# Recurrent block, sparse attention and two feed-forward layers with RMS norms

A Trainium2 kernel in Tile, and a series of changes to it. Each change is traced through the code, then its result is given.

The kernel carries 512 tokens, held as eight [128, 512] tiles `x`, through a gated linear recurrence, a feed-forward layer, sparse attention and a second feed-forward layer, each fed by an RMS norm and added back to `x`. Weights arrive in the order of the list that `plan` builds: `w()` keeps the loads of three tiles issued, its own and the next two, `_split` turns each raw tile into a high and a low F32R part, and `mm3` multiplies them in three matmuls. The squares of `x` are gathered in `ssum`, with GpSimd gathering the first few of the initial ones in `ssum2`; `norm_finish` sums them over partitions with matmuls against a column of ones, and `norm_spread` writes the broadcast factor `rbc`. Tiles of one name share that tag's slots, and a slot passes on only after every access of its holder. Semaphore waits between engines and DMAs are derived from the tracked reads and writes of each tile.

## The inputs

The reference program's inputs, by name, type and shape:

~~~text
x: float32 [1, 512, 1024]
lru_norm_g: float32 [1, 1024]
lru_w_in: float32 [1, 1024, 2560]
lru_conv_w: float32 [1, 4, 1280]
lru_conv_b: float32 [1, 1280]
lru_gate_w: float32 [1, 2, 10, 128, 128]
lru_gate_b: float32 [1, 2, 1280]
lru_a_param: float32 [1, 1280]
lru_w_out: float32 [1, 1280, 1024]
nsa_norm_g: float32 [1, 1024]
nsa_w_in: float32 [1, 1024, 2608]
nsa_cmp_pos: float32 [1, 2, 32, 64]
nsa_cmp_w1: float32 [1, 2, 2048, 256]
nsa_cmp_b1: float32 [1, 2, 256]
nsa_cmp_w2: float32 [1, 2, 256, 64]
nsa_w_out: float32 [1, 1024, 1024]
ffn_norm_g: float32 [2, 1024]
ffn_w_in: float32 [2, 1024, 6144]
ffn_conv_w: float32 [2, 3, 3072]
ffn_conv_b: float32 [2, 3072]
ffn_w_out: float32 [2, 3072, 1024]
final_norm_g: float32 [1024]
~~~

## The kernel

This version passes the check below. Parts that the changes do not touch are left out, as marked.

~~~python
from contextlib import ExitStack
import numpy as np
import concourse.bass as bass
import concourse.bacc as bacc
import concourse.tile as tile
from concourse import mybir
from concourse.bass_utils import run_bass_kernel_spmd
F32 = mybir.dt.float32
F32R = mybir.dt.float32r
AF = mybir.ActivationFunctionType
ALU = mybir.AluOpType
AX = mybir.AxisListType
NEG = -1e30
NT = 512
KD = 8
NB = 10
NF = 24
DMA = 3
WARM = 10
KG = 4
NP = 10
ORD = (3, 0, 2, 1)
BASE = 10
HP = 100
KA, DEF = 8, 5
FILL = ((-.1, .2), (.2, .5), (.66, .8), (.8, 1.), (1., 1.18), (1.18, 1.36), (1.36, 1.54), (1.68, 1.8),
        (1.8, 2.), (2., 2.25), (2.66, 2.8)) + ((2.3, 2.45), (2.45, 2.6)) + tuple(
            (2.8 + .19 * m, 2.99 + .19 * m) for m in range(6))
SLOPE = [2.0 ** (-0.5 * (h + 1)) for h in range(16)]
P_LRUG, P_NSAG, P_FFNG, P_FING = 0, 8, 16, 32
P_CW, P_CB, P_GB, P_AP = 40, 80, 90, 110
P_FW, P_FB = 120, 264
P_B1, P_POS = 312, 316
P_END = 380
C_ID, C_D, C_DC, C_SC, C_ROW, C_ONE, C_SL = 0, 128, 640, 768, 776, 777, 778
C_END = 794
def constants():
    c = np.zeros((128, C_END), np.float32)
    p = np.arange(128)[:, None]
    c[:, C_ID:C_ID + 128] = np.eye(128)
    d = np.arange(512)[None] - 384 - p
    c[:, C_D:C_D + 512] = np.where(d <= 0, d, NEG)
    for i in range(4):
        t = 128 * i + p
        j = np.arange(32)[None]
        dd = np.where((16 * j + 31 <= t) & (j < 31), 16 * j + 15.5 - t, NEG)
        c[:, C_DC + 32 * i:C_DC + 32 * i + 32] = dd
# ... lines 48 to 50 left out
    c[:, C_ROW] = np.arange(128) >= 31
    c[:, C_ONE] = 1.0
    c[:, C_SL:C_SL + 16] = SLOPE
    return c
class Trunk:
    def __init__(self, ctx, tc, a, stages):
        self.ctx, self.tc, self.a, self.stages = ctx, tc, a, stages
        self.nc = tc.nc
        nc = self.nc
        self.T, self.V, self.S, self.G = nc.tensor, nc.vector, nc.scalar, nc.gpsimd
        ep = lambda **k: ctx.enter_context(tc.tile_pool(**k))
        self.cp = ep(name="cp", bufs=1)
        self.wp = ep(name="wp", bufs=2)
        self.np_ = ep(name="np", bufs=2)
    def plan(self):
        a, w = self.a, []
        nsa = (0, 0)
        if "lru" in self.stages:
            gw = lambda n: (a["lru_gate"][n], 256, True)
            for n in range(NB):
                w.append((a["lru_in"][n], 1024, True))
                w.append((a["lru_in"][NB + n], 1024, True))
                if n > 1:
                    w.append(gw(n - 1))
                if n == 1:
                    w.append(gw(0))
            oa = [(a["lru_oa"][m], 128 * KA, True) for m in range(KD)]
            ob = [(a["lru_ob"][m], 128 * (NB - KA), True) for m in range(KD)]
            w += [gw(NB - 1)] + oa[:DEF] + ob[:DEF]
            for m in range(DEF, KD):
                w += [oa[m], ob[m]]
        for l in range(2):
            if l == 1 and "nsa" in self.stages:
                n0 = len(w)
                w += self.nsa_plan()
                nsa = (n0, len(w) + DMA)
            if f"ffn{l}" in self.stages:
                for f in range(NF):
                    w.append((a["ffn_in"][l, f], 1024, True))
                    w.append((a["ffn_in"][l, NF + f], 1024, True))
                for m in range(KD):
                    for c in range(3):
                        w.append((a["ffn_out"][l, m, c], 1024, True))
        self.ws, self.wi, self.wd, self.wsp = w, 0, 0, 0
        self.wraw, self.wt = {}, {}
        self.wx_in = lambda i: not nsa[0] <= i < nsa[1]
        self.spl = 2
    def wtile(self, i, dt, name):
        if i % 3 == 2 and self.wx_in(i):
            return self.wx.tile([128, 1024], dt, name=name + "x")
        return self.wp.tile([128, 1024], dt, name=name)
    def _dma(self, i):
        src, n, sp = self.ws[i]
        raw = self.wtile(i, F32, "wraw")
        self.wraw[i] = raw
        if i > 0:
            self.nc.sync.dma_start(raw[:, :n], src)
    def _split(self, i):
        src, n, sp = self.ws[i]
        raw = self.wraw.pop(i)
        hi = self.wtile(i, F32R, "whi")
        lo = self.wtile(i, F32R, "wlo")
        for c in ([slice(0, n // 2), slice(n // 2, n)] if i == 0 else [slice(0, n)]):
            self.S.activation(hi[:, c], raw[:, c], AF.Copy)
            self.V.tensor_sub(lo[:, c], raw[:, c], hi[:, c].bitcast(F32))
        self.wt[i] = (hi, lo)
    def w(self):
        i = self.wi
        self.wi += 1
        while self.wd < min(i + DMA, len(self.ws)):
            self._dma(self.wd)
            self.wd += 1
        while self.wsp < min(i + 1 + self.spl, len(self.ws)):
            with self.tc.high_priority(offset=HP):
                self._split(self.wsp)
            self.wsp += 1
        return self.wt.pop(i)
    def mm3(self, ps, wh, wl, xh, xl, first, last):
        mm = self.T.matmul
        mm(ps, wh, xh, start=first, stop=False)
        mm(ps, wh, xl, start=False, stop=False)
        mm(ps, wl, xh, start=False, stop=last)
    def proj(self, ps, w, xs, ks, nk=KD, M=128, off=0):
        hi, lo = w
        for j, k in enumerate(ks):
            xh, xl = xs[k]
            sl = slice(j * M, (j + 1) * M)
            self.mm3(ps, hi[:, sl], lo[:, sl], xh, xl, k == 0, k == nk - 1)
    def tact(self, out, in_, func, **k):
        ins = self.S.activation(out, in_, func, **k)
        ins = getattr(ins, "ins", ins)
        grp = {AF.Tanh: AF.Sigmoid}.get(func, func)
        if grp == self.tgrp:
            deps = [] if self.manual else self.tins[:1]
        else:
            deps, self.tins, self.tgrp = self.tins, [], grp
        for d in deps:
            self.tc.add_manual_dep(ins, d, mybir.DependencyInfo(
                mybir.DependencyClass.NoSync, mybir.DependencyReason.DATA), reason="table order")
        self.tins.append(ins.name)
    def norm_begin(self, gcol):
        self.gcol = gcol
        self.ssum = self.np_.tile([128, NT], F32, name="ssum", bufs=1)
        self.xs = [None] * KD
    def norm_add(self, k, split=True):
        if split:
            self.norm_split(k)
        self.norm_sq(k, k == 0)
    def norm_split(self, k):
        x = self.x[k]
        g = self.prm[:, self.gcol + k:self.gcol + k + 1]
        xh = self.cp.tile([128, NT], F32R, name=f"xh{k}")
        xl = self.cp.tile([128, NT], F32R, name=f"xl{k}")
        self.S.activation(xh, x, AF.Copy, scale=g)
        self.V.scalar_tensor_tensor(xl, x, g, xh.bitcast(F32), op0=ALU.mult, op1=ALU.subtract)
        self.xs[k] = (xh, xl)
    def norm_sq(self, k, first):
        x = self.x[k]
        if first:
            self.S.activation(self.ssum, x, AF.Square)
        else:
            sq = self.np_.tile([128, NT], F32, name="sq")
            self.S.activation(sq, x, AF.Square)
            self.V.tensor_add(self.ssum, self.ssum, sq)
    def norm_finish(self, newps):
        T, V = self.T, self.V
        ps = newps()
        parts = [self.ssum] + ([self.ssum2] if self.ssum2 is not None else [])
        self.ssum2 = None
        for t in range(4):
            for j, s in enumerate(parts):
                T.matmul(ps[:, t:t + 1], s[:, 128 * t:128 * t + 128], self.cst[:, C_ONE:C_ONE + 1],
                         start=(j == 0), stop=(j == len(parts) - 1))
        v = self.np_.tile([128, 4], F32, name="nv", bufs=1)
        V.tensor_scalar(v, ps[:, :4], 1.0 / 1024.0, 1e-6, op0=ALU.mult, op1=ALU.add)
        self.rtok = self.np_.tile([128, 4], F32, name="rtok", bufs=1)
        self.G.tensor_tensor(self.rtok, v, self.mhalf, op=ALU.pow)
    def norm_spread(self, newps):
        T = self.T
        ps = newps()
        for t in range(4):
            T.matmul(ps[:, 128 * t:128 * t + 128], self.rtok[:, t:t + 1].to_broadcast([128, 128]),
                     self.ident, start=True, stop=True)
        self.rbc = self.np_.tile([128, NT], F32, name="rbc", bufs=1)
        self.S.activation(self.rbc, ps, AF.Copy)
    def start(self):
        nc, a = self.nc, self.a
        self.prm = self.cp.tile([128, P_END], F32, name="prm")
        self.cst = self.cp.tile([128, C_END], F32, name="cst")
        self.x = [self.cp.tile([128, NT], F32, name=f"x{k}") for k in range(KD)]
        self.plan()
        self.tins, self.tgrp, self.manual = [], None, False
        self.mhalf = self.cp.tile([128, 4], F32, name="mhalf")
        self.V.memset(self.mhalf, -0.5)
        warm = self.cp.tile([128, 4], F32, name="warm")
        self.S.activation(warm, self.mhalf, AF.Copy)
        self._dma(0)
        src, n, _ = self.ws[0]
        h0, h1 = slice(0, n // 2), slice(n // 2, n)
        nc.scalar.dma_start(self.prm[:, :P_CW], a["prm"][:, :P_CW])
        nc.sync.dma_start(self.wraw[0][:, h0], src[:, h0])
        for k in range(KD):
            nc.sync.dma_start(self.x[k], a["x"][k])
            if k == 1:
                nc.sync.dma_start(self.wraw[0][:, h1], src[:, h1])
            if k == 4:
                self._dma(1)
                self.wd = 2
        nc.scalar.dma_start(self.cst, a["cst"])
        nc.scalar.dma_start(self.prm[:, P_CW:], a["prm"][:, P_CW:])
        self.ident = self.cst[:, C_ID:C_ID + 128]
    def warm_up(self, n):
        z = self.np_.tile([128, NT], F32R, name="ssum", bufs=1)
        self.V.memset(z.bitcast(F32), 0.0)
        with self.tc.tile_pool(name="warm_ps", bufs=1, space=bass.MemoryType.PSUM) as p:
            ps = p.tile([128, NT], F32, name="warm")
            for _ in range(n):
                self.T.matmul(ps, z[:, :128], z, start=True, stop=True)
    def run(self):
        wx = ExitStack()
        extra = lambda: wx.enter_context(self.tc.tile_pool(name="wx", bufs=1))
        self.wx = extra()
        self.warm_up(WARM)
        self.start()
        st = self.stages
        g0 = {"lru": P_LRUG, "ffn0": P_FFNG, "nsa": P_NSAG, "ffn1": P_FFNG + 8}
        seq = [s for s in ("lru", "ffn0", "nsa", "ffn1") if s in st]
        self.norm_begin(g0[seq[0]])
        self.ssum2 = self.np_.tile([128, NT], F32, name="rbc", bufs=1)
        for k in range(KD):
            self.norm_split(k)
            if k < KG:
                sq = self.ssum2 if k == 0 else self.np_.tile([128, NT], F32, name="sq")
                self.G.tensor_mul(sq, self.x[k], self.x[k])
                if k > 0:
                    self.G.tensor_add(self.ssum2, self.ssum2, sq)
            else:
                self.norm_sq(k, k == KG)
            if k in (0, 4):
                self._split(self.wsp)
                self.wsp += 1
        for s, nx in zip(seq, seq[1:] + [None]):
            self.next_g = g0[nx] if nx else P_FING
            self.next_split = nx is not None
            if s == "lru":
                self.lru()
            elif s == "nsa":
                wx.close()
                self.spl = 1
                self.nsa()
                self.wx = extra()
                self.spl = 2
            else:
                self.ffn(int(s[-1]))
        if self.next_split or seq[-1][:3] != "ffn":
            with self.tc.tile_pool(name="fin_ps", bufs=2, space=bass.MemoryType.PSUM) as fp:
                for _ in self.final(slice(0, NT), lambda: fp.tile([128, NT], F32, name="acc")):
                    pass
        wx.close()
    def resid(self, m, ps, last=True):
        self.V.tensor_add(self.x[m], ps, self.x[m])
        if last:
            if m == 0:
                self.norm_begin(self.next_g)
            self.norm_add(m, self.next_split)
    def final(self, ts, newps, sq=None):
        T, V, prm = self.T, self.V, self.prm
        n = (ts.stop - ts.start) // 128
        parts = [self.ssum[:, ts]] + ([sq] if sq is not None else [])
        ps = newps()
        for t in range(n):
            for j, p in enumerate(parts):
                T.matmul(ps[:, t:t + 1], p[:, 128 * t:128 * t + 128], self.cst[:, C_ONE:C_ONE + 1],
                         start=(j == 0), stop=(j == len(parts) - 1))
        v = self.np_.tile([128, 4], F32, name="fv")
        V.tensor_scalar(v[:, :n], ps[:, :n], 1.0 / 1024.0, 1e-6, op0=ALU.mult, op1=ALU.add)
        rt = self.np_.tile([128, 4], F32, name="frt")
        self.G.tensor_tensor(rt[:, :n], v[:, :n], self.mhalf[:, :n], op=ALU.pow)
        yield
        ps = newps()
        for t in range(n):
            T.matmul(ps[:, 128 * t:128 * t + 128], rt[:, t:t + 1].to_broadcast([128, 128]),
                     self.ident, start=True, stop=True)
        for k in range(KD):
            x = self.x[k][:, ts]
            if "raw" not in self.stages:
                V.scalar_tensor_tensor(x, x, prm[:, P_FING + k:P_FING + k + 1], ps[:, :128 * n],
                                       op0=ALU.mult, op1=ALU.mult)
            (self.nc.scalar if k % 2 else self.nc.sync).dma_start(self.a["out"][k][:, ts], x)
    def lru(self):
        S, V, G, T, prm = self.S, self.V, self.G, self.T, self.prm
        with ExitStack() as s:
            hp = s.enter_context(self.tc.tile_pool(name="lru_h", bufs=1))
            p = s.enter_context(self.tc.tile_pool(name="lru_t", bufs=2))
            acc = s.enter_context(self.tc.tile_pool(name="lru_ps", bufs=6, space=bass.MemoryType.PSUM))
            col = lambda c: prm[:, c:c + 1]
            newacc = lambda: acc.tile([128, NT], F32, name="acc")
            py, px, pg = {}, {}, {}
            y, xc, xcs, r, ig, u, sq = {}, {}, {}, {}, {}, {}, {}
            hy = {}
            def project(d, n):
                d[n] = acc.tile([128, NT], F32, name="acc")
                self.proj(d[n], self.w(), self.xs, range(KD))
            def yev(n):
                y[n] = hp.tile([128, NT], F32R, name=f"hh{n}").bitcast(F32)
                V.tensor_mul(y[n], py[n], self.rbc)
            def conv(n):
                xr = p.tile([128, NT], F32, name="xr")
                V.tensor_mul(xr, px[n], self.rbc)
                xc[n] = p.tile([128, NT], F32, name="xc", bufs=3)
                S.activation(xc[n], xr, AF.Identity, scale=col(P_CW + 30 + n), bias=col(P_CB + n))
                for k in (2, 1, 0):
                    d = 3 - k
                    V.scalar_tensor_tensor(xc[n][:, d:], xr[:, :NT - d], col(P_CW + 10 * k + n),
                                           xc[n][:, d:], op0=ALU.mult, op1=ALU.add)
                ch = p.tile([128, NT], F32R, name="ch")
                cl = p.tile([128, NT], F32R, name="cl")
                S.activation(ch, xc[n], AF.Copy)
                V.tensor_sub(cl, xc[n], ch.bitcast(F32))
                xcs[n] = (ch, cl)
            def gate_mm(n):
                hi, lo = self.w()
                pg[n] = []
                for j in range(2):
                    ps = acc.tile([128, NT], F32, name="pg", bufs=2)
                    sl = slice(128 * j, 128 * j + 128)
                    self.mm3(ps, hi[:, sl], lo[:, sl], *xcs[n], True, True)
                    pg[n].append(ps)
            def gate_act(n):
                r[n] = hp.tile([128, NT], F32R, name=f"hl{n}").bitcast(F32)
                ig[n] = p.tile([128, NT], F32, name="ig", bufs=6)
                self.tact(r[n], pg[n][0], AF.Sigmoid, bias=col(P_GB + n))
                self.tact(ig[n], pg[n][1], AF.Sigmoid, bias=col(P_GB + 10 + n))
                u[n] = p.tile([128, NT], F32, name="u", bufs=6)
                self.tact(u[n], r[n], AF.Tanh, scale=self.sp[:, 0, n:n + 1])
                G.tensor_mul(ig[n], ig[n], xc[n])
            def exps(ns):
                for n in ns:
                    self.tact(r[n], r[n], AF.Exp, scale=self.sp[:, 1, n:n + 1])
            def sqrts(ns):
                for n in ns:
                    sq[n] = p.tile([128, NT], F32, name="sqr", bufs=5)
                    self.tact(sq[n], u[n], AF.Sqrt)
            def gelus(ns):
                for n in ns:
                    self.tact(y[n], y[n], AF.Gelu_apprx_tanh)
            def back1(n):
                V.scalar_tensor_tensor(u[n], r[n], 1.0, u[n], op0=ALU.add, op1=ALU.mult)
                S.activation(r[n], u[n], AF.Copy, scale=-1.0, bias=1.0)
                V.tensor_mul(ig[n], ig[n], sq[n])
            def back2(n):
                V.scalar_tensor_tensor(ig[n], r[n], 1.0, ig[n], op0=ALU.add, op1=ALU.mult)
                V.tensor_tensor_scan(u[n], r[n], ig[n], 0.0, op0=ALU.mult, op1=ALU.add)
                G.tensor_mul(u[n], u[n], y[n])
            def back3(n):
                hh = hp.tile([128, NT], F32R, name=f"hh{n}")
                hl = hp.tile([128, NT], F32R, name=f"hl{n}")
                S.activation(hh, u[n], AF.Copy)
                V.tensor_sub(hl, u[n], hh.bitcast(F32))
                hy[n] = (hh, hl)
            groups = [[n, n + 1] for n in range(0, NB, 2)]
            late = []
            def at(d, *fs):
                while len(late) <= d:
                    late.append([])
                late[d] += fs
            def tick():
                if late:
                    for f in late.pop(0):
                        f()
            def burst(ns):
                at(0, lambda: exps(ns))
                at(1, lambda: sqrts(ns))
                at(2, lambda: gelus(ns))
                for j, n in enumerate(ns):
                    at(2 + j, lambda n=n: back1(n))
                    at(3 + j, lambda n=n: back2(n))
                    at(4 + j, lambda n=n: back3(n))
            last = {g[-1]: g for g in groups}
            for n in range(NB):
                if n != 1:
                    project(py, n)
                if n > 0:
                    conv(n - 1)
                if n > 1:
# ... lines 396 to 398 left out
                tick()
                project(px, n)
                if n > 0:
                    gate_mm(n - 1)
                if n == 0:
                    self.norm_finish(newacc)
                    project(py, 1)
                    self.norm_spread(newacc)
                    self.sp = self.softplus(hp)
                yev(n)
                tick()
            def outp(ps, ks):
                hi, lo = self.w()
                for j, k in enumerate(ks):
                    sl = slice(j * 128, j * 128 + 128)
                    self.mm3(ps, hi[:, sl], lo[:, sl], *hy[k], k == 0, k == NB - 1)
            conv(NB - 1)
            gate_act(NB - 2)
# ... lines 417 to 426 left out
            for m in range(DEF):
                po[m] = acc.tile([128, NT], F32, name="acc")
# ... lines 429 to 432 left out
            for m in range(DEF, KD):
                po[m] = acc.tile([128, NT], F32, name="acc")
# ... lines 435 to 437 left out
    def softplus(self, hp):
        V, S = self.V, self.S
        t = lambda nm: hp.tile([128, NB], F32, name="sp_" + nm)
        z, nz, mx, ab, ex = t("z"), t("nz"), t("mx"), t("ab"), t("ex")
        V.tensor_scalar(z, self.prm[:, P_AP:P_AP + NB], -1.0, None, op0=ALU.mult)
        V.tensor_scalar(mx, z, 0.0, None, op0=ALU.max)
        V.scalar_tensor_tensor(ab, z, -1.0, z, op0=ALU.mult, op1=ALU.max)
        self.tact(ex, ab, AF.Exp, scale=-1.0)
        d, q, q2, po = t("d"), t("q"), t("q2"), t("po")
        V.tensor_scalar(d, ex, 2.0, None, op0=ALU.add)
        V.reciprocal(d, d)
        V.tensor_mul(q, ex, d)
        V.tensor_mul(q2, q, q)
        V.tensor_scalar(po, q2, 2.0 / 17.0, 2.0 / 15.0, op0=ALU.mult, op1=ALU.add)
        for k in (13, 11, 9, 7, 5, 3, 1):
            V.tensor_mul(po, po, q2)
            V.tensor_scalar(po, po, 2.0 / k, None, op0=ALU.add)
        V.tensor_mul(po, po, q)
        V.tensor_add(po, po, mx)
        sp = hp.tile([128, 2, NB], F32, name="sp")
        V.tensor_scalar(sp[:, 0], po, 4.0, None, op0=ALU.mult)
        V.tensor_scalar(sp[:, 1], po, -8.0, None, op0=ALU.mult)
        return sp
    def ffn(self, l):
        S, V, prm = self.S, self.V, self.prm
        col = lambda c: prm[:, c:c + 1]
        with ExitStack() as s:
            hp = s.enter_context(self.tc.tile_pool(name=f"ffn_h{l}", bufs=1))
            p = s.enter_context(self.tc.tile_pool(name=f"ffn_t{l}", bufs=2))
            acc = s.enter_context(self.tc.tile_pool(name=f"ffn_ps{l}", bufs=8, space=bass.MemoryType.PSUM))
            h = []
            for f in range(NF):
                pa = acc.tile([128, NT], F32, name="acc")
                self.proj(pa, self.w(), self.xs, range(KD))
                newacc = lambda: acc.tile([128, NT], F32, name="acc")
                if f == 0:
                    self.norm_finish(newacc)
                pb = acc.tile([128, NT], F32, name="acc")
                self.proj(pb, self.w(), self.xs, range(KD))
                if f == 0:
                    self.norm_spread(newacc)
                ar = p.tile([128, NT], F32, name="ar")
                V.tensor_mul(ar, pa, self.rbc)
                t = p.tile([128, NT], F32, name="t")
                c = P_FW + 72 * l + f
# ... lines 483 to 488 left out
                b = p.tile([128, NT], F32, name="b")
                V.tensor_mul(b, pb, self.rbc)
                V.tensor_mul(b, b, t)
                hh = hp.tile([128, NT], F32R, name=f"fh{f}")
                hl = hp.tile([128, NT], F32R, name=f"fl{f}")
                S.activation(hh, b, AF.Copy)
                V.tensor_sub(hl, b, hh.bitcast(F32))
                h.append((hh, hl))
            for m in range(KD if self.next_split else KD - 1):
                ps = newacc()
                for c in range(3):
                    self.proj(ps, self.w(), h, range(8 * c, 8 * c + 8), nk=NF)
                self.resid(m, ps)
            if not self.next_split:
                m = KD - 1
                ws = [self.w() for c in range(3)]
                fin = iter(())
                for hf in range(2):
                    ts = slice(256 * hf, 256 * hf + 256)
                    hs = [(a[:, ts], b[:, ts]) for a, b in h]
                    ps = newacc()
                    for c in range(3):
                        self.proj(ps[:, :256], ws[c], hs, range(8 * c, 8 * c + 8), nk=NF)
                        next(fin, None)
                    V.tensor_add(self.x[m][:, ts], ps[:, :256], self.x[m][:, ts])
                    sq = self.np_.tile([128, NT], F32, name="sq")
                    S.activation(sq[:, :256], self.x[m][:, ts], AF.Square)
                    fin = self.final(ts, newacc, sq[:, :256])
                for _ in fin:
                    pass
    def nsa_plan(self):
        a = self.a
        i = lambda m: (a["nsa_in"][m], 1024, True)
        w = [i(m) for m in (8, 9, 10, 11)]
        w += [(a["nsa_v"][c], 1024, True) for c in range(4)]
        w += [(a["nsa_g"], 384, True)]
        w += [i(m) for m in (12, 14, 0, 1)]
        w += [i(m) for m in (2, 3, 13, 15, 4, 5, 6, 7)]
        w += [(a["nsa_out"][h, m], 512, True) for h in range(2) for m in range(KD)]
        return w
    def nsa(self):
        S, V, G, T, prm, cst = self.S, self.V, self.G, self.T, self.prm, self.cst
        tc, a = self.tc, self.a
        with ExitStack() as s:
            kp = s.enter_context(tc.tile_pool(name="nsa_k", bufs=1))
            qp = s.enter_context(tc.tile_pool(name="nsa_q", bufs=4))
            K2h = [kp.tile([128, 2, NT], F32R, name=f"K2h{g}") for g in range(4)]
            K2l = [kp.tile([128, 2, NT], F32R, name=f"K2l{g}") for g in range(4)]
            V2 = kp.tile([128, 4, 2, 4, 128], F32R, name="V2")
            Kch = kp.tile([128, 4, 32], F32R, name="Kch")
            Kcl = kp.tile([128, 4, 32], F32R, name="Kcl")
            Vc = kp.tile([128, 4, 128], F32R, name="Vc")
            gtok = kp.tile([128, 4, 48], F32, name="gtok")
            Q = {}
            def project():
                ps = newacc()
                self.proj(ps, self.w(), self.xs, range(KD))
                return ps
            def q_parts(m, ps):
                st = {}
                def qn():
                    st["qn"] = qp.tile([128, NT], F32, name="qn", bufs=1)
                    V.scalar_tensor_tensor(st["qn"], ps(), cst[:, C_SC + m:C_SC + m + 1], self.rbc,
                                           op0=ALU.mult, op1=ALU.mult)
                def ahi():
                    qa = Q[2 * m] = qp.tile([128, NT], F32R, name="qa")
                    S.activation(qa[:64], st["qn"][:64], AF.Copy)
                def bhi():
                    qb = Q[2 * m + 1] = qp.tile([128, NT], F32R, name="qb")
                    S.activation(qb[64:], st["qn"][64:], AF.Copy)
                def alo():
                    qa = Q[2 * m]
                    V.tensor_sub(qa[64:], st["qn"][:64], qa[:64].bitcast(F32))
                def blo():
                    qb = Q[2 * m + 1]
                    V.tensor_sub(qb[:64], st["qn"][64:], qb[64:].bitcast(F32))
                return [(0, "V", qn), (1, "S", ahi), (2, "S", bhi), (2, "V", alo), (3, "V", blo)]
            def k_parts(br, j, ps):
                st = {}
                def kn():
                    st["kn"] = qp.tile([128, NT], F32, name="qn", bufs=1)
                    V.tensor_mul(st["kn"], ps(), self.rbc)
                def hi(gg, o):
                    S.activation(K2h[2 * j + gg][64 * o:64 * o + 64, br], st["kn"][64 * gg:64 * gg + 64], AF.Copy)
                def lo(gg, o):
                    g = 2 * j + gg
                    V.tensor_sub(K2l[g][64 * o:64 * o + 64, br], st["kn"][64 * gg:64 * gg + 64],
                                 K2h[g][64 * gg:64 * gg + 64, br].bitcast(F32))
                r = [(0, "V", kn)]
                for n, (gg, o) in enumerate(((0, 0), (1, 1), (0, 1), (1, 0))):
                    r.append((1 + n, "S", lambda gg=gg, o=o: hi(gg, o)))
                    r.append((2 + n, "V", lambda gg=gg, o=o: lo(gg, o)))
                return r
            def q_tile(m):
                ps = project()
                for d, e, f in q_parts(m, lambda: ps):
                    f()
            def k_tile(br, j):
                ps = project()
                for d, e, f in k_parts(br, j, lambda: ps):
                    f()
            cs = s.enter_context(ExitStack())
            cp = cs.enter_context(tc.tile_pool(name="nsa_c", bufs=1))
            accp = cs.enter_context(tc.tile_pool(name="nsa_acc", bufs=4, space=bass.MemoryType.PSUM))
            newacc = lambda: accp.tile([128, NT], F32, name="acc")
            vps = cs.enter_context(tc.tile_pool(name="nsa_vps", bufs=1, space=bass.MemoryType.PSUM))
            Gt = [cp.tile([128, 16, 4, 31], F32, name=f"G{kv}") for kv in range(2)]
            for kv in range(2):
                for j in range(2):
# ... lines 598 to 601 left out
                    t0 = cp.tile([128, NT], F32, name="t0", bufs=2)
# ... lines 603 to 615 left out
            pv = [vps.tile([128, NT], F32, name=f"v{t}") for t in range(4)]
# ... lines 617 to 640 left out
            gT = qp.tile([128, NT], F32, name="qn", bufs=1)
# ... lines 642 to 652 left out
            for kv in range(2):
                pm = [newacc() for _ in range(2)]
                for c in range(4):
                    raw = cp.tile([128, 1024], F32, name="w1", bufs=3)
# ... lines 657 to 663 left out
                hd = cp.tile([128, 2, 4, 32], F32, name=f"hid{kv}")
# ... lines 665 to 669 left out
            w2 = cp.tile([128, 512], F32, name="w2")
# ... lines 671 to 678 left out
            hv4 = cp.tile([128, 2, 4, 4, 32], F32, name="hv4")
# ... lines 680 to 692 left out
            ap_ = s.enter_context(tc.tile_pool(name="nsa_a", bufs=2))
            ps_ = s.enter_context(tc.tile_pool(name="nsa_ps", bufs=1, space=bass.MemoryType.PSUM))
            newT = lambda: ps_.tile([128, NT], F32, name="pT", bufs=3)
            newS = lambda: ps_.tile([128, NT], F32, name="pS", bufs=2)
            newP = lambda dt: ap_.tile([128, NT], dt, name="P", bufs=NP)
            oT = {}
            Vz = ap_.tile([128, 4, 128], F32R, name="Vz", bufs=1)
            G.memset(Vz.bitcast(F32), 0.0)
            todo = {}
            def at(step, eng, f):
                todo.setdefault(step, {}).setdefault(eng, []).append(f)
            Pc, Ps, Po = {}, {}, {}
            afill = lambda: ps_.tile([128, NT], F32, name="fill", bufs=1)
            def compressed(g, s0, d):
# ... lines 707 to 709 left out
                def qk(i):
                    if i == 0:
                        st["pc"] = afill()
                    for r in range(4):
                        lq = Q[4 * g + r][:, 128 * i:128 * i + 128]
                        co = st["pc"][:, 128 * i + 32 * r:128 * i + 32 * r + 32]
                        T.matmul(co, lq, Kch[:, g], start=True, stop=False)
                        T.matmul(co, lq, Kcl[:, g], start=False, stop=True)
                def add():
                    st["X"] = ap_.tile([128, NT], F32, name="X", bufs=1)
                    dt = cst[:, C_DC:C_DC + 128].rearrange("p (i c) -> p i c", c=32)
                    V.tensor_add(v4(st["X"]), v4(st["pc"]), dt.unsqueeze(2).to_broadcast([128, 4, 4, 32]))
                def mx():
                    st["mx"] = ap_.tile([128, 16], F32, name="mx", bufs=1)
                    V.reduce_max(st["mx"], v3(st["X"]), axis=AX.X)
                def sub():
                    V.tensor_sub(v3(st["X"]), v3(st["X"]), st["mx"].unsqueeze(2).to_broadcast([128, 16, 32]))
                def slope():
                    sl = cst[:, C_SL + 4 * g:C_SL + 4 * g + 4].unsqueeze(2).to_broadcast([128, 4, 32])
                    for i in range(4):
                        G.tensor_mul(v4(st["X"])[:, i], v4(st["X"])[:, i], sl)
                def norm():
                    sm = st["sm"] = ap_.tile([128, 4, 4], F32, name="smc", bufs=1)
                    V.reduce_sum(sm.rearrange("p i r -> p (i r)"), v3(st["X"]), axis=AX.X)
                    V.reciprocal(sm, sm)
                    V.tensor_mul(sm, sm, gtok[:, :, 4 * g:4 * g + 4])
                def scale():
                    sm = st["sm"].rearrange("p i r -> p (i r)").unsqueeze(2)
                    G.tensor_mul(v3(st["X"]), v3(st["X"]), sm.to_broadcast([128, 16, 32]))
                def tr():
                    st["pt"] = newT()
                    for i in range(4):
                        ts = slice(128 * i, 128 * i + 128)
                        T.transpose(st["pt"][:, ts], st["X"][:, ts], self.ident)
                def hi():
                    ph = ap_.tile([128, NT], F32R, name="ch", bufs=1)
                    S.activation(ph, st["pt"], AF.Copy)
                    Pc[g] = [ph]
                def lo():
                    pl = ap_.tile([128, NT], F32R, name="cl", bufs=1)
                    V.tensor_sub(pl, st["pt"], Pc[g][0].bitcast(F32))
                    Pc[g].append(pl)
                    for r in range(4):
                        q = slice(32 * r, 32 * r + 32)
                        V.tensor_copy(Vz[q, r], Vc[q, g].bitcast(F32))
# ... lines 755 to 767 left out
            def scores(u, steps):
# ... lines 769 to 774 left out
                def qk(b):
                    st["sp", b] = newS()
                    for r in range(b * per, b * per + per):
                        lq = Q[4 * g + r][:, qs]
                        so = st["sp", b][:, n * (r % per):n * (r % per) + n]
                        T.matmul(so, lq, K2h[g][:, br, :n], start=True, stop=False)
                        T.matmul(so, lq, K2l[g][:, br, :n], start=False, stop=True)
                def red(b):
                    if b == 0:
                        st["sm"] = ap_.tile([128, 4], F32, name="sm", bufs=3)
                        st["nm"] = ap_.tile([128, 4], F32, name="nm")
                        st["c"] = ap_.tile([128, 4], F32, name="c", bufs=3)
                    pt = newP(F32)
                    for r in range(b * per, b * per + per):
                        o = n * (r % per)
                        Ps[u].append(pt[:, o:o + n])
                        V.tensor_tensor_reduce(pt[:, o:o + n], st["sp", b][:, o:o + n],
                                               cst[:, C_D + 384 - 128 * i:C_D + 512], -SLOPE[4 * g + r],
                                               3e38, ALU.add, ALU.min, accum_out=st["nm"][:, r:r + 1])
                def ex(b):
                    for r in range(b * per, b * per + per):
                        pp = Ps[u][r]
                        self.tact(pp, pp, AF.Exp, scale=-1.0, bias=st["nm"][:, r:r + 1],
                                  accum_out=st["sm"][:, r:r + 1])
                def cc(r0, r1):
                    c = st["c"][:, r0:r1]
                    gc = 16 * (br + 1) + 4 * g
                    V.reciprocal(c, st["sm"][:, r0:r1])
                    V.tensor_mul(c, c, gtok[:, i, gc + r0:gc + r1])
                def sc(r):
                    G.tensor_scalar(Ps[u][r], Ps[u][r], st["c"][:, r:r + 1], 1.0, op0=ALU.mult, op1=ALU.mult)
# ... lines 806 to 819 left out
            def values(u, steps):
# ... lines 821 to 823 left out
                def tr(kt):
                    st["t", kt] = newT()
                    for r in range(4):
                        T.transpose(st["t", kt][:, 128 * r:128 * r + 128],
                                    Ps[u][r][:, 128 * kt:128 * kt + 128], self.ident)
                def hi(kt):
                    st["h", kt] = ap_.tile([128, NT], F32R, name="ph", bufs=3)
                    S.activation(st["h", kt], st["t", kt], AF.Copy)
                def lo(kt):
                    st["l", kt] = self.np_.tile([128, NT], F32R, name="sq")
                    V.tensor_sub(st["l", kt], st["t", kt], st["h", kt].bitcast(F32))
                def pv(kt):
                    if br == 0 and kt == 0:
                        Po[g, i] = ps_.tile([128, NT], F32, name="pO", bufs=2)
                    po = Po[g, i]
                    last = br == 1 and kt == i
                    T.matmul(po, V2[:, kt, br, g], st["h", kt], start=(br == 0 and kt == 0), stop=False)
                    if last:
                        for r in range(4):
                            for pc in Pc[g]:
                                T.matmul(po[:, 128 * r:128 * r + 128], Vz[:, r], pc[:, qs],
                                         start=False, stop=False)
                    T.matmul(po, V2[:, kt, br, g], st["l", kt], start=False, stop=last)
# ... lines 847 to 855 left out
                def tmp():
                    st["tmp"] = self.np_.tile([128, 4, 128], F32, name="ssum", bufs=1)
                    S.activation(st["tmp"][:64], pov()[64:], AF.Copy)
                def add():
                    st["o"] = ap_.tile([128, 2, 128], F32, name="Ou", bufs=1)
                    for e in range(2):
                        V.tensor_add(st["o"][64 * e:64 * e + 64], pov()[:64, e::2], st["tmp"][:64, e::2])
                def ohi():
                    if g not in oT:
                        pl_, hn, ln = (ap_, f"oh{g}", f"ol{g}") if g < 2 else (kp, f"K2h{g - 2}", f"K2l{g - 2}")
                        oT[g] = (pl_.tile([128, 2, NT], F32R, name=hn, bufs=1),
                                 pl_.tile([128, 2, NT], F32R, name=ln, bufs=1))
                    S.activation(oT[g][0][:, :, qs], st["o"], AF.Copy)
                def olo():
                    oh, ol = oT[g]
                    V.tensor_sub(ol[:, :, qs], st["o"], oh[:, :, qs].bitcast(F32))
# ... lines 872 to 875 left out
            def proj_in(kind, x):
                def run(steps):
                    st = {}
                    def ch(k):
                        if k == 0:
                            st["ps"], st["w"] = afill(), self.w()
                        hi, lo = st["w"]
                        sl = slice(128 * k, 128 * k + 128)
                        self.mm3(st["ps"], hi[:, sl], lo[:, sl], *self.xs[k], k == 0, k == KD - 1)
                    for k in range(KD):
                        at(steps[k], "T", lambda k=k: ch(k))
                    s1 = steps[-1] + 1
                    if kind == "q":
                        parts = q_parts(x, lambda: st["ps"])
                    else:
                        parts = k_parts(*x, lambda: st["ps"])
                    for d, e, f in parts:
                        at(s1 + d, e, f)
                return KD, run
            def proj_out(hf, m, newps):
                def run(steps):
                    st = {}
                    def ch(j):
                        if j == 0:
                            st["ps"], st["w"] = newps(), self.w()
                        hi, lo = st["w"]
                        sl = slice(128 * j, 128 * j + 128)
                        oh, ol = oT[2 * hf + j // 2]
                        self.mm3(st["ps"], hi[:, sl], lo[:, sl], oh[:, j % 2], ol[:, j % 2], j == 0, j == 3)
                    for j in range(4):
                        at(steps[j], "T", lambda j=j: ch(j))
                    at(steps[-1] + 1, "V", lambda: self.resid(m, st["ps"], last=(hf == 1)))
# ... lines 908 to 968 left out
def body(tc, a, stages=("lru", "ffn0", "nsa", "ffn1")):
    with ExitStack() as ctx:
        Trunk(ctx, tc, a, stages).run()
# ... lines 972 to 1015 left out
def kernel(**inputs):
    nc = bacc.Bacc("TRN2", target_bir_lowering=False, num_devices=1)
    arrays, a = {}, {}
    for name, v in pack(inputs).items():
        arrays[f"in_{name}_dram"] = v
        a[name] = nc.dram_tensor(f"in_{name}_dram", v.shape, mybir.dt.from_np(v.dtype),
                                 kind="ExternalInput").ap()
    a["out"] = nc.dram_tensor("out_0_dram", (8, 128, 512), F32, kind="ExternalOutput").ap()
# ... lines 1024 to 1029 left out
~~~

## The check

Each version is built for the chip and then run in the instruction-level simulator with its race detector on. The run must end, and the outputs must be finite and agree with the reference within bounds. A version can fail by a data race (a PSUM bank conflict among them), a semaphore race, a deadlock, NaN or inf, wrong values, a read of memory that it has not written, or a refusal by the build. The simulator fills memory that was never written with NaN and refuses most reads of bytes that still belong to an earlier tile. Tile gives a tile its slot at its first write; tiles of one tag take their slots in the order in which the code first writes them, while other ready work may be reordered; a deadlock over slots is found when the kernel is built.

## Change 1, to the kernel above

~~~diff
--- before.py
+++ after.py
@@ -17,7 +17,7 @@
 NF = 24
 DMA = 3
 WARM = 10
-KG = 4
+KG = 5
 NP = 10
 ORD = (3, 0, 2, 1)
 BASE = 10
@@ -219,18 +219,16 @@
         nc.scalar.dma_start(self.cst, a["cst"])
         nc.scalar.dma_start(self.prm[:, P_CW:], a["prm"][:, P_CW:])
         self.ident = self.cst[:, C_ID:C_ID + 128]
-    def warm_up(self, n):
+    def warm_up(self, newps, n):
         z = self.np_.tile([128, NT], F32R, name="ssum", bufs=1)
         self.V.memset(z.bitcast(F32), 0.0)
-        with self.tc.tile_pool(name="warm_ps", bufs=1, space=bass.MemoryType.PSUM) as p:
-            ps = p.tile([128, NT], F32, name="warm")
-            for _ in range(n):
-                self.T.matmul(ps, z[:, :128], z, start=True, stop=True)
+        ps = newps()
+        for _ in range(n):
+            self.T.matmul(ps, z[:, :128], z, start=True, stop=True)
     def run(self):
         wx = ExitStack()
         extra = lambda: wx.enter_context(self.tc.tile_pool(name="wx", bufs=1))
         self.wx = extra()
-        self.warm_up(WARM)
         self.start()
         st = self.stages
         g0 = {"lru": P_LRUG, "ffn0": P_FFNG, "nsa": P_NSAG, "ffn1": P_FFNG + 8}
~~~

The change raises `KG` to 5, gives `warm_up` a `newps` argument in place of its own PSUM pool, and drops the call to it from `run`. Two things are to be checked: whether each `x[k]` is squared exactly once into `ssum2` or `ssum` with `ssum` first written at `k == KG`, and whether nothing later depends on the tile `z` that `warm_up` wrote in the `ssum` slot.

With `KG = 5` the branch `if k < KG` takes k = 0..4. `self.G.tensor_mul(sq, self.x[k], self.x[k])` writes `ssum2` itself at k = 0; for k = 1..4 it writes a tile `sq` that `self.G.tensor_add(self.ssum2, self.ssum2, sq)` adds. The other branch runs `self.norm_sq(k, k == KG)` for k = 5, 6, 7. At 5 `first` is true and `self.S.activation(self.ssum, x, AF.Square)` fills all 512 columns; 6 and 7 are added on VectorE. Five and three make eight, and `norm_finish` adds both parts into each column of `ps`.

`z` is a local name of `warm_up`, read by the matmul in the same body, whose `ps` is local as well. The Square at k = 5 is a plain write of the whole `ssum` tile, so it uses no zeros left in the slot. With the call gone, that write is the slot's first and waits for no earlier holder. In PSUM each column opens with `start=(j == 0)`, so earlier bank contents do not enter the sums.

Verdict: it passes the check.

Result: the version passed the check.

## Change 2, to the kernel above

~~~diff
--- before.py
+++ after.py
@@ -102,17 +102,15 @@
     def _dma(self, i):
         src, n, sp = self.ws[i]
         raw = self.wtile(i, F32, "wraw")
+        self.nc.sync.dma_start(raw[:, :n], src)
         self.wraw[i] = raw
-        if i > 0:
-            self.nc.sync.dma_start(raw[:, :n], src)
     def _split(self, i):
         src, n, sp = self.ws[i]
         raw = self.wraw.pop(i)
         hi = self.wtile(i, F32R, "whi")
         lo = self.wtile(i, F32R, "wlo")
-        for c in ([slice(0, n // 2), slice(n // 2, n)] if i == 0 else [slice(0, n)]):
-            self.S.activation(hi[:, c], raw[:, c], AF.Copy)
-            self.V.tensor_sub(lo[:, c], raw[:, c], hi[:, c].bitcast(F32))
+        self.S.activation(hi[:, :n], raw[:, :n], AF.Copy)
+        self.V.tensor_sub(lo[:, :n], raw[:, :n], hi[:, :n].bitcast(F32))
         self.wt[i] = (hi, lo)
     def w(self):
         i = self.wi
~~~

The change makes `_dma` load every weight tile in full, tile 0 included, and makes `_split` convert each tile in one pass, while `start` keeps its two half loads. Two things are to be checked: whether the repeated writes of `wraw[0]` are ordered against each other and before the reads in `_split`, and whether `raw[:, :n]` is wholly loaded whenever `_split` reads it.

`start` now issues three loads into `wraw[0]`: columns 0..1023 in `_dma(0)`, then `h0` (0..511), then `h1` (512..1023) after `x[1]`. All are on the `nc.sync` queue, which does not order them: the Trainium skill, "DMA: Bandwidth & Descriptors", states that of two DMAs on one queue the earlier may finish writing later. They write one tracked tile, however, so each half load carries a write-after-write wait for the full load. `_split(0)` is called in `run` after `start` has returned, and its reads wait for all three. The halves copy the same `src` bytes again, so the contents do not change.

For later tiles `w()` first raises `wd` to i + 3, then `wsp` to i + 3 with `spl = 2`, or i + 2 with `spl = 1`. Every `_dma` therefore stands before its `_split`, and `_split(1)` at k = 4 follows `_dma(1)` in `start`. Both use the same `:n`. The conversion is elementwise, so one pass over 1024 columns equals two over 512.

Verdict: it passes the check.

Result: the version passed the check.

## Change 3, to the kernel above

~~~diff
--- before.py
+++ after.py
@@ -17,7 +17,7 @@
 NF = 24
 DMA = 3
 WARM = 10
-KG = 4
+KG = 3
 NP = 10
 ORD = (3, 0, 2, 1)
 BASE = 10
~~~

The change lowers `KG` from 4 to 3, so GpSimd squares three of the `x` tiles and `norm_sq` handles the other five. Two things are to be checked: whether the two `sq` slots pass between the GpSimd and `norm_sq` users only after each tile's last read, and whether `ssum` and `ssum2` together hold each square exactly once, with `ssum` initialised at `k == KG`.

Tag `sq` has the two slots of `np_`. With `KG = 3` its tiles are those of k = 1, 2 on GpSimd and k = 4..7 in `norm_sq`; k = 0 writes `ssum2` and k = 3 writes `ssum`. Each `sq` tile has two accesses, the square that writes it and the add that reads it, and its slot is released after both. Tiles 1 and 2 fill the slots. The Square of k = 4 waits for the add of k = 1, which needs only `x[0]` and `x[1]`; the later ones wait likewise for an earlier add. No add needs a later tile, so a slot always comes free, and never before its last read.

`first` is `k == KG`, true at k = 3, where `self.S.activation(self.ssum, x, AF.Square)` writes all 512 columns. Its slot was held by `z`, released after ten warm-up matmuls that need only the memset. `ssum` then gains k = 4..7, and `ssum2` holds k = 0, 1, 2. Five and three make eight, and `norm_finish` reads both parts.

Verdict: it passes the check.

Result: the version passed the check.

## Change 4, to the kernel above

~~~diff
--- before.py
+++ after.py
@@ -388,8 +388,7 @@
                     at(4 + j, lambda n=n: back3(n))
             last = {g[-1]: g for g in groups}
             for n in range(NB):
-                if n != 1:
-                    project(py, n)
+                project(py, n)
                 if n > 0:
                     conv(n - 1)
                 if n > 1:
@@ -402,7 +401,6 @@
                     gate_mm(n - 1)
                 if n == 0:
                     self.norm_finish(newacc)
-                    project(py, 1)
                     self.norm_spread(newacc)
                     self.sp = self.softplus(hp)
                 yev(n)
~~~

The change moves the projection of `py[1]` from between `norm_finish` and `norm_spread` to the start of its own loop iteration. Two things are to be checked: whether the sequence of `self.w()` calls still matches the order of weights in `plan`, and whether the `acc` tiles, taken in the new order, each find a slot whose earlier tile can be released by work that does not wait on them.

`plan` lists `lru_in[0]`, `lru_in[10]`, `lru_in[1]`, `lru_in[11]`, `gw(0)`. In iteration 0 `self.w()` is called for `py[0]` and `px[0]`. The call for `py[1]` used to come third, before `norm_spread`; now it opens iteration 1. The lines it moves past are `norm_spread`, `softplus`, `yev(0)` and a `tick` whose `late` is still empty, and none of them calls `self.w()`. It is still the third call and takes entry 2; `px[1]` takes entry 3 and `gate_mm(0)` entry 4.

Tag `acc` has six slots. The new order is `py[0]`, `px[0]`, the tile of `norm_finish`, the tile of `norm_spread`, `py[1]`, `px[1]`: six tiles, none of which waits. `py[2]` is the seventh. The `norm_finish` tile is released by `V.tensor_scalar(v, ps[:, :4], ...)`, the `norm_spread` tile by the copy into `self.rbc`, `py[0]` by `yev(0)` and `px[0]` by the `V.tensor_mul` of `conv(0)`. All of these stand before `py[2]` in the code and need no result of it, so a slot comes free.

Verdict: it passes the check.

Result: the version passed the check.

## Change 5, on top of change 1

~~~diff
--- before.py
+++ after.py
@@ -17,7 +17,7 @@
 NF = 24
 DMA = 3
 WARM = 10
-KG = 5
+KG = 4
 NP = 10
 ORD = (3, 0, 2, 1)
 BASE = 10
~~~

The change lowers `KG` from 5 to 4 in the version whose `run` does not call `warm_up`, so GpSimd squares four `x` tiles and `norm_sq` the rest. Two things are to be checked: whether the `sq` slots rotate between GpSimd and `norm_sq` without a tile being overwritten before its last read, and whether `ssum` is initialised at `k == KG` and, with `ssum2`, counts each square once.

Tag `sq` has two slots. With `KG = 4` its tiles in code order are k = 1, 2, 3, squared on GpSimd, and k = 5, 6, 7, squared by `self.S.activation(sq, x, AF.Square)`. A slot is released after the square that wrote its tile and the add that read it. Tiles 1 and 2 fill the slots. The GpSimd adds all update `ssum2`, so they run in the order 1, 2, 3: tile 3 takes the slot of 1, and tile 5 waits for the add of 2. Tiles 6 and 7 each wait for an earlier add in the same way. No add depends on a later `sq` tile, so every wait ends, and no tile is overwritten before its add has read it.

At k = 4 the argument `k == KG` is true, and the Square into `self.ssum` writes all 512 columns. It is the first write in the `ssum` slot, as `run` makes no `z`. The adds of 5, 6 and 7 follow. `ssum` holds four squares and `ssum2` the squares of 0..3, and `norm_finish` reads both in its eight matmuls.

Verdict: it passes the check.

Result: the version passed the check.

## Change 6, on top of change 5

~~~diff
--- before.py
+++ after.py
@@ -303,6 +303,7 @@
             acc = s.enter_context(self.tc.tile_pool(name="lru_ps", bufs=6, space=bass.MemoryType.PSUM))
             col = lambda c: prm[:, c:c + 1]
             newacc = lambda: acc.tile([128, NT], F32, name="acc")
+            self.warm_up(newacc, WARM)
             py, px, pg = {}, {}, {}
             y, xc, xcs, r, ig, u, sq = {}, {}, {}, {}, {}, {}, {}
             hy = {}
~~~

The change calls `warm_up(newacc, WARM)` inside `lru`, right after `newacc` is defined and after `run` has accumulated the squares. Two things are to be checked: whether the single `ssum` slot can pass from `self.ssum` to `z` without waiting on work that follows the warm-up, and whether the warm-up's `acc` tile can receive its first write before the `acc` tiles of `project` and `norm_finish` need theirs.

Tag `ssum` has `bufs=1`. `run` gives the slot to `self.ssum` with the Square at k = 4, and k = 5, 6, 7 add into it. Its last readers are four matmuls of `norm_finish`, which `lru` calls at `n == 0`, after the new line. `z` has the same tag, and its first write is `self.V.memset(z.bitcast(F32), 0.0)`. That memset must wait for the four matmuls, which are work that follows the warm-up.

Tag `acc` has six slots, and `ps = newps()` in `warm_up` and in `norm_finish` both draw on it. In code order the first writes are the warm-up's `ps`, `py[0]`, `px[0]`, the `ps` of `norm_finish`. Slots suffice, but one tag's tiles are first written in that order. So `norm_finish` waits for the first warm-up matmul, which reads `z` and waits for the memset, which waits for the slot that `norm_finish` must release.

The circle is closed. The projections stand behind it too: weights 0 and 1 keep both `whi` slots, weight 3 cannot be split, and the raw loads stop behind it.

Verdict: it deadlocks.

Result: the version deadlocked.

~~~text
DeadlockException: Deadlock detected!
Tile ssum_170 (needed by I-171, InstMemset from kernel.py::224) is waiting for a slot of tag 'ssum' (without tag= or offset=, a tile's tag is its name) of pool 'np' (bufs=1); all of that tag's slots are held by ssum_97.
Tile wraw_377 (needed by I-378, InstDMACopy from kernel.py::107) is waiting for a slot of tag 'wraw' (without tag= or offset=, a tile's tag is its name) of pool 'wp' (bufs=2); all of that tag's slots are held by wraw_215, wraw_259.
Tile whi_217 (needed by I-219, InstActivation from kernel.py::114) is waiting for a slot of tag 'whi' (without tag= or offset=, a tile's tag is its name) of pool 'wp' (bufs=2); all of that tag's slots are held by whi_104, whi_136.
[cut]
~~~

## Change 7, on top of change 1

~~~diff
--- before.py
+++ after.py
@@ -303,6 +303,7 @@
             acc = s.enter_context(self.tc.tile_pool(name="lru_ps", bufs=6, space=bass.MemoryType.PSUM))
             col = lambda c: prm[:, c:c + 1]
             newacc = lambda: acc.tile([128, NT], F32, name="acc")
+            self.warm_up(newacc, WARM)
             py, px, pg = {}, {}, {}
             y, xc, xcs, r, ig, u, sq = {}, {}, {}, {}, {}, {}, {}
             hy = {}
~~~

The change adds a call of `warm_up(newacc, WARM)` at the head of `lru`, with `KG` at 5. Two things are to be checked: whether the first write of the warm-up's `acc` tile can precede those of the later `acc` tiles, including the one in `norm_finish`, and whether `z` can take the one `ssum` slot while `norm_finish` still receives the sums held in `self.ssum`.

`newacc` makes tiles of tag `acc`, six slots. After the diff the first four tiles of that tag come in this code order: the `ps` of `warm_up`, `py[0]`, `px[0]`, the `ps` of `norm_finish`. Free slots are not short, but tiles of one tag are first written in code order. The first write of the warm-up's `ps` is a matmul that reads `z`. Until `z` exists, neither projection nor any matmul of `norm_finish` can start.

`z` is a tile of tag `ssum`, `bufs=1`. The slot belongs to `self.ssum`, filled by the Square at k = 5 and the adds of 6 and 7. It is released after its last read, the four matmuls in `norm_finish` that take `self.ssum` as a part, so the sums are never overwritten early; instead `self.V.memset(z.bitcast(F32), 0.0)` waits. The memset waits for `norm_finish`, `norm_finish` for the warm-up's `ps`, that `ps` for `z`, and `z` for the memset.

Nothing breaks the ring. With no projection running, weights 0 and 1 hold both `whi` slots and weight 2 the `whix` slot, so splits and loads jam as well.

Verdict: it deadlocks.

Result: the version deadlocked.

~~~text
DeadlockException: Deadlock detected!
Tile wraw_377 (needed by I-378, InstDMACopy from kernel.py::107) is waiting for a slot of tag 'wraw' (without tag= or offset=, a tile's tag is its name) of pool 'wp' (bufs=2); all of that tag's slots are held by wraw_215, wraw_259.
Tile ssum_170 (needed by I-171, InstMemset from kernel.py::224) is waiting for a slot of tag 'ssum' (without tag= or offset=, a tile's tag is its name) of pool 'np' (bufs=1); all of that tag's slots are held by ssum_97.
Tile whi_217 (needed by I-219, InstActivation from kernel.py::114) is waiting for a slot of tag 'whi' (without tag= or offset=, a tile's tag is its name) of pool 'wp' (bufs=2); all of that tag's slots are held by whi_104, whi_138.
[cut]
~~~
